# A change to a kernel

A Trainium2 kernel in Tile. Each change is traced through the code before it is run; then its result is given, and at the end why.

## The inputs

From the reference program:

~~~python
D_MODEL = 1024
BATCH = 1
SEQ = 512
DEPTH = 2
GRID_W = 64
CTX_LEN = 256
N_EVEN = (DEPTH + 1) // 2
N_ODD = DEPTH // 2
LAST_EVEN = (DEPTH - 1) - (DEPTH - 1) % 2
EPS = 1e-6
N_MOD = 9
D_FF = 2816
A_HEADS = D_MODEL // 256
A_HEAD_DIM = 64
A_V_DIM = 2 * A_HEAD_DIM
A_WIDTH = A_HEADS * A_V_DIM
Q_BLOCK = 128
ROPE_BASE = 10000.0
ROPE_FREQS = A_HEAD_DIM // 4
B_GROUPS = D_MODEL // 256
B_GROUP_CH = 128
B_WIDTH = B_GROUPS * B_GROUP_CH
B_CHUNK = 128
Q_COLS = A_HEADS * 2 * A_HEAD_DIM
K_COLS = A_HEADS * 2 * A_HEAD_DIM
V_COLS = A_HEADS * A_V_DIM
Z_COLS = 2 * B_WIDTH
IN_COLS = Q_COLS + K_COLS + V_COLS + Z_COLS
MIX_WIDTH = A_WIDTH + B_WIDTH
C_GROUPS = 4
C_GROUP_CH = D_MODEL // C_GROUPS
kernel_name = "hybrid_diffattn_gmlp_fnet_macaron_dit"
_first_inputs = setup_inputs
_narrow_inputs = setup_inputs
~~~

The reference program's inputs, by name, type and shape:

~~~text
x: float32 [1, 512, 1024]
c: float32 [1, 1024]
ctx: float32 [1, 256, 1024]
c_ctx: float32 [1024]
ada_w: float32 [2, 1024, 9216]
ada_b: float32 [2, 9216]
ffn_w_gu: float32 [2, 2, 1024, 5632]
ffn_w_down: float32 [2, 2, 2816, 1024]
mix_w_in: float32 [1, 1024, 2560]
mix_w_out: float32 [1, 1024, 1024]
diff_lambda: float32 [1, 4, 64]
diff_subln_g: float32 [1, 128]
sgu_norm_g: float32 [1, 4, 128]
sgu_norm_b: float32 [1, 4, 128]
sgu_w: float32 [1, 4, 128, 128]
sgu_b: float32 [1, 4, 128]
fourier_w_out: float32 [1, 1024, 1024]
fourier_b_out: float32 [1, 1024]
final_norm_g: float32 [1024]
~~~

## The kernel

This version passes the check below.

~~~python
from contextlib import ExitStack, contextmanager
from functools import partial
import numpy as np
import concourse.bass as bass
import concourse.tile as tile
from concourse import mybir
from concourse._compat import with_exitstack
from concourse.masks import make_identity
F32 = mybir.dt.float32
F32R = mybir.dt.float32r
BF16 = mybir.dt.bfloat16
AF = mybir.ActivationFunctionType
ALU = mybir.AluOpType
AX = mybir.AxisListType
PSUM = bass.MemoryType.PSUM
P = 128
D = 1024
KD = D // P
T = 512
TC = 256
DFF = 2816
NJ = DFF // P
NMOD = 9
EPS = 1e-6
LAM_INIT = 0.2
SLOTS, TEMPS, WEIGHTS, KEPT = 56, 7, 3, 3
TAIL_FIRST, TAIL_SPLIT = 6, 4
NORM_AT, MOD_AT = 2, 3
DOWN_AT = (0, 0, 0, 0, 3, 0)
ADA0 = dict(early=4, late=4, first_down=2, down=1, ctx=1)
ADA1 = dict(begin=2, end=20, a=2.2, b=3)
FILL = (1.3, 0.5)
EXPAND_AT = (0, 1, 2, 5)
OUT_W_AT = (2, 2, 3, 4, 5, 6, 7, 7)
@with_exitstack
def kernel_body(ctx, tc, a):
    nc = tc.nc
    cpool = ctx.enter_context(tc.tile_pool(name="cpool", bufs=1))
    spool = ctx.enter_context(tc.tile_pool(name="spool", bufs=SLOTS))
    wpool = ctx.enter_context(tc.tile_pool(name="wpool", bufs=WEIGHTS))
    pairs = ctx.enter_context(tc.tile_pool(name="pairs", bufs=2, space=PSUM))
    singles = ctx.enter_context(tc.tile_pool(name="singles", bufs=4, space=PSUM))
    tpool_ = ctx.enter_context(tc.tile_pool(name="tpool_", bufs=TEMPS))
    def slot(shape, dtype, name):
        return spool.tile(shape, dtype, tag="s", name=name)
    def temp(shape, dtype, name):
        return tpool_.tile(shape, dtype, tag="t", name=name)
    ident = cpool.tile([P, P], F32, name="ident")
    make_identity(nc, ident)
    ones_d = cpool.tile([P, P], F32, name="ones_d")
    warm = cpool.tile([P, 1], F32, name="warm")
    ones_e = cpool.tile([P, P], F32, name="ones_e")
    nc.vector.memset(ones_d, 1.0 / D)
    nc.vector.memset(ones_e, 1.0 / P)
    eps_t = cpool.tile([P, 1], F32, name="eps_t")
    nc.vector.memset(eps_t, EPS)
    eps_p = cpool.tile([P, P], F32, name="eps_p")
    nc.vector.memset(eps_p, EPS)
    NV = 2 * 72 + 8 + 8 + 1
    vecs = cpool.tile([P, NV], F32, name="vecs")
    ab = [vecs[:, l * 72:(l + 1) * 72] for l in range(2)]
    fb = vecs[:, 144:152]
    fng = vecs[:, 152:160]
    subg = vecs[:, 160:161]
    modx = [cpool.tile([P, 72], F32, name=f"modx{l}") for l in range(2)]
    modc = cpool.tile([P, 40], F32, name="modc")
    lam = cpool.tile([P, 1], F32, name="lam")
    g08 = cpool.tile([P, 1], F32, name="g08")
    mfb = cpool.tile([P, 8], F32, name="mfb")
    uid = [0]
    def nm(s):
        uid[0] += 1
        return f"{s}_{uid[0]}"
    DVE, ACT, SP = mybir.EngineType.DVE, mybir.EngineType.Activation, mybir.EngineType.SP
    def mark(*engines):
        traced = nc.cur_bb.bb.instructions
        return [next(i for i in reversed(traced) if i.engine == e) for e in engines or (DVE, ACT)]
    @contextmanager
    def behind(last):
        with ExitStack() as st:
            for i in last or ():
                st.enter_context(tc.issue_after(i))
            yield
    fill_in = []
    def bank(name):
        if fill_in:
            return fill_in[0]
        return singles.tile([P, 512], F32, tag="ps", name=nm(name))
    def banks(name):
        return pairs.tile([P, 2, 512], F32, tag="pp", name=nm(name))
    def halves(n, name):
        return [t[:, q:q + 256] for t in [bank(name) for _ in range(n // 2)] for q in (0, 256)]
    def ends(q, k, nk):
        return k == 0 and q % 2 == 0, k == nk - 1 and q % 2 == 1
    def split(src, shape, mk, name):
        hi = mk(shape, F32R, nm(name + "h"))
        lo = mk(shape, F32R, nm(name + "l"))
        nc.scalar.copy(hi, src)
        nc.vector.tensor_tensor(lo, src, hi.bitcast(F32), ALU.subtract)
        return hi, lo
    def load_w(src, shape, keep=False, pin=None):
        n = int(np.prod(shape[1:]))
        if keep:
            assert n <= 512
            raw = wpool.tile([P, 512], F32, tag="rk", name=nm("rk"), bufs=KEPT)
            wl = slot([P, 512], F32R, nm("ws"))
            wh = slot([P, 512], F32R, nm("ws"))
        else:
            wl = wpool.tile([P, 1024], F32R, tag="wl", name=nm("wl"))
            wh = wpool.tile([P, 1024], F32R, tag="wh", name=nm("wh"))
            raw = wpool.tile([P, 1024], F32, tag="raw", name=nm("raw"))
        out = []
        for t in (raw, wh, wl):
            t = t[:, :n]
            if len(shape) == 3:
                t = t.rearrange("p (k c) -> p k c", k=shape[1])
            out.append(t)
        raw, wh, wl = out
        nc.sync.dma_start(raw, src)
        nc.scalar.copy(wh, raw)
        with behind(pin):
            nc.vector.tensor_tensor(wl, raw, wh.bitcast(F32), ALU.subtract)
        return wh, wl
    def mm3(ps, w, x, first, last):
        nc.tensor.matmul(ps, w[0], x[0], start=first, stop=False)
        nc.tensor.matmul(ps, w[1], x[0], start=False, stop=False)
        nc.tensor.matmul(ps, w[0], x[1], start=False, stop=last)
    def rsqrt(v, w, eps=EPS, mk=None):
        r0 = (mk or temp)([P, w], F32, nm("r0"))
        va = temp([P, w], F32, nm("va"))
        sq = temp([P, w], F32, nm("rq"))
        nc.scalar.activation(r0, v, AF.Abs_reciprocal_sqrt, bias=eps_t)
        nc.vector.tensor_scalar(va, v, eps, None, ALU.add)
        nc.scalar.activation(sq, r0, AF.Square)
        nc.vector.scalar_tensor_tensor(sq, sq, -0.5, va, ALU.mult, ALU.mult)
        nc.vector.scalar_tensor_tensor(r0, sq, 1.5, r0, ALU.add, ALU.mult)
        return r0
    class Norm:
        def __init__(self, w):
            self.w, self.acc, self.last = w, None, None
        def add(self, x, last=False):
            sq = temp([P, self.w], F32, nm("sq"))
            nc.scalar.activation(sq, x, AF.Square)
            if self.acc is None:
                self.acc = sq
                nc.scalar.activation(warm, sq[:, 0:1], AF.Abs_reciprocal_sqrt, bias=eps_t)
            elif last:
                self.last = sq
            else:
                nc.vector.tensor_tensor(self.acc, self.acc, sq, ALU.add)
        def rstd(self, mk=None):
            ps = bank("nps")[:, :self.w]
            if self.last is not None:
                nc.tensor.matmul(ps, ones_d, self.acc, start=True, stop=False)
                nc.tensor.matmul(ps, ones_d, self.last, start=False, stop=True)
            else:
                nc.tensor.matmul(ps, ones_d, self.acc, start=True, stop=True)
            self.r = rsqrt(ps, self.w, mk=mk)
    def modulated(x, r, scale1, shift, hi, lo, w):
        t = temp([P, w], F32, nm("mt"))
        nc.vector.scalar_tensor_tensor(t, x, scale1, r, ALU.mult, ALU.mult)
        nc.scalar.activation(hi, t, AF.Identity, bias=shift)
        nc.vector.scalar_tensor_tensor(lo, t, shift, hi.bitcast(F32), ALU.add, ALU.subtract)
    class Ada:
        def __init__(self, pool, loaded=True):
            self.pool = pool
            self.cb = pool.tile([P, D], F32, tag="cb", name=nm("cb"), bufs=1)
            if loaded:
                nc.sync.dma_start(self.cb, a["cb"])
                nc.scalar.activation(self.cb, self.cb, AF.Silu)
            self.ccb = None
        def ctx(self):
            self.ccb = self.pool.tile([P, D], F32, tag="ccb", name=nm("ccb"), bufs=1)
            nc.sync.dma_start(self.ccb, a["ccb"])
            nc.scalar.activation(self.ccb, self.ccb, AF.Silu)
        def load(self, l, i):
            w = self.pool.tile([P, D], F32, tag="aw", name=nm("aw"))
            nc.sync.dma_start(w, a["adaT"][l, i])
            return w
        def dot(self, w, out, c):
            junk = self.pool.tile([P, D], BF16, tag="junk", name=nm("junk"), bufs=1)
            nc.vector.scalar_tensor_tensor(junk, w, 1.0, c, ALU.mult, ALU.mult, accum_out=out)
        def one(self, l, i, with_c=False):
            w = self.load(l, i)
            self.dot(w, modx[l][:, i:i + 1], self.cb)
            if with_c:
                self.dot(w, modc[:, i:i + 1], self.ccb)
        def fin(self, dst, l, j, k=None):
            s = slice(8 * j, 8 * j + 8) if k is None else slice(8 * j + k, 8 * j + k + 1)
            one = 1.0 if j in (1, 4, 7) else 0.0
            nc.vector.scalar_tensor_tensor(dst[:, s], dst[:, s], one, ab[l][:, s], ALU.add, ALU.add)
            if j in (2, 8):
                nc.vector.tensor_scalar(dst[:, s], dst[:, s], 0.5, None, ALU.mult)
    def col(m, j, k):
        return m[:, 8 * j + k:8 * j + k + 1]
    xs = [cpool.tile([P, T], F32, name=f"x{k}") for k in range(KD)]
    def hpair(k):
        return (slot([P, T], F32R, nm(f"hh{k}")), slot([P, T], F32R, nm(f"hl{k}")))
    def hview(h, s):
        return (h[0][:, s], h[1][:, s])
    SEG = [slice(0, 256), slice(256, 512)]
    FULL = slice(0, T)
    def residual(ps, xt, gt):
        nc.vector.scalar_tensor_tensor(xt, ps, gt, xt, ALU.mult, ALU.add)
    def down(wsrc, k0, nk, outs, hook=None):
        for m in range(KD):
            w = load_w(wsrc(m, k0, nk), [P, nk, P])
            for xt, yt, gt, wd in outs:
                ps = bank("dps")[:, :wd]
                for i in range(nk):
                    mm3(ps, (w[0][:, i], w[1][:, i]), yt(k0 + i), i == 0, i == nk - 1)
                residual(ps, xt(m), gt(m))
            if hook is not None:
                hook(m)
    def tail_w(wsrc, k0, nk):
        return [load_w(wsrc(m, k0, nk), [P, nk, P], True) for m in range(KD)]
    calls = [0]
    def down_tails(ws, k0, nk, tails, first=None):
        pending = late = None
        norm_at = DOWN_AT[calls[0]]
        calls[0] += 1
        for ti, (xt, yt, gt, wd, (each, rstd, end)) in enumerate(tails):
            if first is not None and first[ti] is not None:
                first[ti](pending[0])
                pending[1](0, TAIL_FIRST)
                late = partial(pending[1], TAIL_FIRST, KD)
                pending = None
                if len(first) > len(tails):
                    first[-1]()
            if pending is not None:
                late = partial(pending[1], TAIL_SPLIT, KD)
            for m0 in (0, 4):
                if m0 and ti == len(tails) - 1:
                    for m in range(4, KD):
                        ps = (bank("dps") if m < 6 else banks("dps")[:, 0])[:, :wd]
                        for i in range(nk):
                            mm3(ps, (ws[m][0][:, i], ws[m][1][:, i]), yt(k0 + i), i == 0, i == nk - 1)
                        residual(ps, xt(m), gt(m))
                        each(m)
                    if late is not None:
                        late()
                    break
                ps = halves(4, "dps")
                for i in range(nk):
                    for q in range(4):
                        w = ws[m0 + q]
                        mm3(ps[q], (w[0][:, i], w[1][:, i]), yt(k0 + i), *ends(q, i, nk))
                    if m0 == 0 and i == norm_at and pending is not None:
                        pending[0]()
                for q in range(4):
                    residual(ps[q], xt(m0 + q), gt(m0 + q))
                for q in range(4):
                    each(m0 + q)
                if m0 == 0 and pending is not None:
                    pending[1](0, TAIL_SPLIT)
            else:
                if late is not None:
                    late()
            pending = (rstd, end)
        return pending
    def kept(src):
        ws = [load_w(src[:, b * 4:b * 4 + 4], [P, 4, P], True) for b in range(2)]
        return lambda k: (ws[k // 4][0][:, k % 4], ws[k // 4][1][:, k % 4])
    def first_w(l, i):
        return [kept(a["wgu"][2 * l + i, j, q]) for j in range(2) for q in range(2)]
    def ffn(l, i, h, gate, tails, chunks, mid=None, ctx=None, extra=None, start=None, w1=None, ahead=None, between=None):
        li = 2 * l + i
        acts, actc = {}, {}
        def evac(g, u, wd, hi, lo):
            s = temp([P, wd], F32, nm("sil"))
            nc.scalar.activation(s, g, AF.Silu)
            p = temp([P, wd], F32, nm("prod"))
            nc.vector.tensor_tensor(p, s, u, ALU.mult)
            nc.scalar.copy(hi, p)
            nc.vector.tensor_tensor(lo, p, hi.bitcast(F32), ALU.subtract)
        def act_tiles(j):
            if j not in acts:
                acts[j] = (slot([P, T], F32R, nm("ah")), slot([P, T], F32R, nm("al")))
            return acts[j]
        def gu_x(j, w, sg, hook=None):
            wd = sg.stop - sg.start
            g = bank("g")[:, :wd]
            u = bank("u")[:, :wd]
            for o, ww in ((g, w[0]), (u, w[1])):
                for k in range(KD):
                    mm3(o, ww(k), hview(h[k], sg), k == 0, k == KD - 1)
                    if hook is not None and o is u and k == NORM_AT:
                        hook()
            hi, lo = act_tiles(j)
            evac(g, u, wd, hi[:, sg], lo[:, sg])
        pins = []
        def at_mid(mid, k):
            if k == MOD_AT:
                mid[0]()
                mid[1]()
                pins.extend(mark())
        def gu_first(nj, sg, weights, before=None, after=None):
            wd = sg.stop - sg.start
            if wd == T:
                o = [bank("gu") for _ in range(4)] + [t[:, b] for t in (banks("gu"), banks("gu")) for b in range(2)]
            else:
                o = halves(2 * nj, "gu")
            for k in range(KD):
                if before is not None:
                    before(k)
                w = weights(k)
                for i, ps in enumerate(o):
                    mm3(ps, w(i), hview(h[k], sg), *(ends(i, k, KD) if wd < T else (k == 0, k == KD - 1)))
                if after is not None:
                    after(k)
            for j in range(nj):
                hi, lo = act_tiles(j)
                evac(o[2 * j], o[2 * j + 1], wd, hi[:, sg], lo[:, sg])
        def gu_c(j, w, hook=None):
            b = bank("gc").rearrange("p (a t) -> p a t", a=2)
            for i, ww in enumerate(w):
                for k in range(KD):
                    mm3(b[:, i], ww(k), hcv(k), k == 0, k == KD - 1)
                    if hook is not None and i == 1 and k == NORM_AT:
                        hook()
            t = slot([P, 2, TC], F32R, nm("ac"))
            actc[j] = t
            evac(b[:, 0], b[:, 1], TC, t[:, 0], t[:, 1])
        def wgu(j):
            out = []
            for q in range(2):
                w = load_w(a["wgu"][li, j, q], [P, KD, P])
                out.append(lambda k, w=w: (w[0][:, k], w[1][:, k]))
            return out
        def wsrc(m, k0, nk):
            return a["wdn"][li, m][:, k0:k0 + nk]
        def hcv(k):
            return ctx["h"][k][:, 0], ctx["h"][k][:, 1]
        def yc(k):
            return actc[k][:, 0], actc[k][:, 1]
        if start is not None:
            gu_first(4, FULL, *start)
            j1 = 4
        else:
            def weights(k):
                return lambda i: w1[i](k)
            gu_first(2, SEG[0], weights, after=lambda k: at_mid(mid, k))
            gu_first(2, SEG[1], weights)
            j1 = 2
        last = len(chunks) - 1
        for ci, (c0, cn) in enumerate(chunks):
            if ci == last:
                with behind(mark(DVE, ACT, SP) if li == 0 else None):
                    ws = tail_w(wsrc, c0, cn)
            for j in range(max(j1, c0), c0 + cn):
                with behind(pins if j < 4 else None):
                    w = wgu(j)
                if j == NJ - 1:
                    if ctx is not None:
                        gu_c(j, w)
                    gu_x(j, w, SEG[0])
                    first = [None] * (len(tails) - 1) + [partial(gu_x, j, w, SEG[1])]
                    if between is not None:
                        first.append(between)
                else:
                    gu_x(j, w, FULL)
                    if ctx is not None and ci > 0:
                        gu_c(j, w)
                    first = None
                if j == NJ - 3:
                    wn = ahead()
                if extra is not None:
                    extra(j)
            if ci < last:
                outs = [(lambda m: xs[m], lambda k: acts[k], gate, T)]
                if ctx is not None and ci > 0:
                    outs.append((cx, yc, ctx["gate"], TC))
                down(wsrc, c0, cn, outs, hook=None if extra is None else lambda m: extra(ci, m))
            if ctx is not None and ci == 1:
                for b0, bn in chunks[:1]:
                    for j in range(b0, b0 + bn):
                        gu_c(j, wgu(j))
                        extra(-1)
                    down(wsrc, b0, bn, [(cx, yc, ctx["gate"], TC)])
        tl = []
        for kind, aft in tails:
            if kind == "ctx":
                tl.append((cx, yc, ctx["gate"], TC, aft))
            else:
                tl.append((lambda m, sg=kind: xs[m][:, sg], lambda k, sg=kind: hview(acts[k], sg), gate,
                           kind.stop - kind.start, aft))
        return down_tails(ws, *chunks[-1], tl, first), wn
    def next_h(l, js, segs):
        h = []
        tails = []
        for sg in segs:
            wd = sg.stop - sg.start
            n = Norm(wd)
            def each(m, n=n, sg=sg):
                n.add(xs[m][:, sg])
            def rstd(n=n):
                n.rstd()
            def end(a=0, b=KD, n=n, sg=sg, wd=wd):
                if not h:
                    h.extend(hpair(k) for k in range(KD))
                for k in range(a, b):
                    hi, lo = hview(h[k], sg)
                    modulated(xs[k][:, sg], n.r, col(modx[l], js + 1, k), col(modx[l], js, k), hi, lo, wd)
            tails.append((sg, (each, rstd, end)))
        return h, tails
    rtok = cpool.tile([P, 4, 2], F32, name="rtok")
    def fourier_h(segs):
        h = []
        tails = []
        for sg in segs:
            n = Norm(256)
            def scaled(a=0, b=KD, sg=sg):
                if not h:
                    h.extend(hpair(k) for k in range(KD))
                for k in range(a, b):
                    hi, lo = hview(h[k], sg)
                    s1 = col(modx[1], 4, k)
                    nc.scalar.activation(hi, xs[k][:, sg], AF.Copy, scale=s1)
                    nc.vector.scalar_tensor_tensor(lo, xs[k][:, sg], s1, hi.bitcast(F32), ALU.mult, ALU.subtract)
            def each(m, n=n, sg=sg, scaled=scaled):
                n.add(xs[m][:, sg])
                if sg.start:
                    scaled(m, m + 1)
            def rstd(n=n, sg=sg):
                ps = bank("nps")[:, :4]
                for i in range(2):
                    nc.tensor.matmul(ps[:, 2 * i:2 * i + 2], n.acc[:, i * P:i * P + P], ones_d[:, 0:2], start=True, stop=True)
                r = rsqrt(ps, 4)
                t0 = sg.start // P
                nc.vector.tensor_copy(rtok[:, t0:t0 + 2], r.rearrange("p (t c) -> p t c", t=2))
            def end(a=0, b=KD, sg=sg, scaled=scaled):
                if not sg.start:
                    scaled(a, b)
            tails.append((sg, (each, rstd, end)))
        return h, tails
    st0 = ExitStack()
    apool = st0.enter_context(tc.tile_pool(name="apool", bufs=2))
    crow = wpool.tile([P, D], F32, tag="raw", name="crow")[0:1]
    nc.sync.dma_start(crow, a["cb"][0:1])
    for k in range(KD):
        nc.sync.dma_start(xs[k], a["xT"][:, k])
    nc.sync.dma_start(vecs, a["vecs"])
    nc.scalar.activation(crow, crow, AF.Silu)
    ada = Ada(apool, False)
    cps = []
    for b in range(2):
        cps.append(bank("cb"))
        nc.tensor.matmul(cps[b], ones_d[0:1], crow[:, b * 512:b * 512 + 512], start=True, stop=True)
    nc.scalar.activation(warm[0:1], crow[:, 0:1], AF.Abs_reciprocal_sqrt, bias=eps_t[0:1])
    ps = bank("nps")
    sqs = []
    for k in range(KD):
        sqs.append(slot([P, T], F32, nm("sq")))
        nc.scalar.activation(sqs[k], xs[k], AF.Square)
        for o, i in ((k - 1, k),) * (k % 2) + ((k - 3, k - 1),) * (k % 4 == 3):
            nc.vector.tensor_tensor(sqs[o], sqs[o], sqs[i], ALU.add)
        if k % 4 == 3:
            nc.tensor.matmul(ps, ones_d, sqs[k - 3], start=k == 3, stop=k == 7)
    for b in range(2):
        nc.scalar.activation(ada.cb[:, b * 512:b * 512 + 512], cps[b], AF.Copy, scale=float(D))
    pins = {"sums": mark()}
    r0 = rsqrt(ps, T)
    pins["norm"] = mark()
    h = [hpair(k) for k in range(KD)]
    def start(k):
        with behind(pins["sums"] if k == 0 else pins["h"] if k == 1 else None):
            for j in (1, 0):
                ada.one(0, 8 * j + k)
                ada.fin(modx[0], 0, j, k)
        modulated(xs[k], r0, col(modx[0], 1, k), col(modx[0], 0, k), h[k][0], h[k][1], T)
        if k == 0:
            pins["h"] = mark()
    def start_w(k):
        with behind(pins["norm"] if k == 0 else pins["h"] if k < 3 else None):
            w = load_w(a["w0"][k], [P, 8, P], pin=pins["h"][:1] if k == 0 else None)
        return lambda i: (w[0][:, i], w[1][:, i])
    cxt = [slot([P, 2, TC], F32, f"cx{k}") for k in range(KD // 2)]
    def cx(m):
        return cxt[m // 2][:, m % 2]
    hc1 = []
    def ctx_h(js, norm, out, ks=range(KD)):
        for k in ks:
            t = slot([P, 2, TC], F32R, nm("hc"))
            out.append(t)
            modulated(cx(k), norm.r, col(modc, js + 1, k), col(modc, js, k), t[:, 0], t[:, 1], TC)
    def modulation(l, j, k, x=True, c=False):
        w = ada.load(l, 8 * j + k)
        for on, dst, src, layer in ((x, modx[l], ada.cb, l), (c, modc, ada.ccb, 0)):
            if on:
                ada.dot(w, dst[:, 8 * j + k:8 * j + k + 1], src)
                ada.fin(dst, layer, j, k)
    nc1 = Norm(TC)
    def ctx_load():
        with behind(mark(SP)):
            for k in range(KD // 2):
                nc.sync.dma_start(cxt[k], a["cxT"][:, 2 * k:2 * k + 2])
            ada.ctx()
    def ctx_add(k):
        for q in range(2):
            nc1.add(cx(2 * k + q))
    def modulations(js, c):
        return [((1 + c) * 1.1, partial(modulation, 0, j, k, c=c)) for j in js for k in range(KD)]
    jobs = [(0, ctx_load)] + modulations([2], True)
    jobs += [(0.7, partial(ctx_add, k)) for k in range(KD // 2)]
    jobs.append((1, nc1.rstd))
    for k in range(KD):
        jobs += [(1.1, partial(modulation, 0, j, k, False, True)) for j in (1, 0)]
        jobs.append((0.8, partial(ctx_h, 0, nc1, hc1, [k])))
    rest = modulations([3, 4], True) + modulations([5, 6, 7, 8], False)
    jobs += rest
    budget = [0]
    def some(us):
        budget[0] += us
        while jobs and budget[0] >= jobs[0][0]:
            c, f = jobs.pop(0)
            budget[0] -= c
            with behind(mark(DVE, ACT, SP) if len(jobs) < len(rest) or not rest else None):
                f()
    def extra0(j, m=None):
        if j == 7 and m is None and len(jobs) > 90:
            while jobs[0][0] > 1.5 or not jobs[0][0]:
                jobs.pop(0)[1]()
        if m is None:
            some(ADA0["ctx"] if j < 0 else ADA0["early"] if j < 8 else ADA0["late"])
        else:
            some(ADA0["first_down"] if j == 0 else ADA0["down"])
        if j == 0 and m == KD - 1:
            while len(jobs) > len(rest):
                jobs.pop(0)[1]()
            budget[0] = 0
    h2, tails = next_h(0, 3, SEG)
    hc2 = []
    nctx = Norm(TC)
    tails.insert(0, ("ctx", (lambda m: nctx.add(cx(m)), lambda: nctx.rstd(slot), lambda a=0, b=KD: None)))
    srcs = [a["wk"][0], a["wq"][0], a["wu"][0], a["wu"][1]]
    ws = []
    def mix_w(n):
        while len(ws) < n:
            ws.append(kept(srcs[len(ws)]))
    mid, _ = ffn(0, 0, h, lambda m: col(modx[0], 2, m), tails, [(0, 8), (8, 5), (13, 5), (18, 4)],
              ctx={"h": hc1, "gate": lambda m: col(modc, 2, m)}, extra=extra0, start=(start_w, start), ahead=lambda: None,
              between=lambda: mix_w(4))
    some(999)
    st0.close()
    stq = ExitStack()
    qpool = stq.enter_context(tc.tile_pool(name="qpool", bufs=4))
    st1 = ExitStack()
    gpool = st1.enter_context(tc.tile_pool(name="gpool", bufs=1))
    lt = gpool.tile([P, 2, 64], F32, name="lt")
    ls = gpool.tile([P, 2], F32, name="ls")
    lamv = gpool.tile([P, 256], F32, name="lamv")
    nc.sync.dma_start(lamv, a["lam"])
    lv = lamv.rearrange("p (a b d) -> p a b d", a=2, b=2)
    nc.vector.tensor_tensor(lt, lv[:, :, 0], lv[:, :, 1], ALU.mult)
    nc.vector.tensor_reduce(ls, lt, AX.X, ALU.add)
    nc.scalar.activation(ls, ls, AF.Exp)
    nc.vector.tensor_tensor(lam, ls[:, 1:2], ls[:, 0:1], ALU.subtract)
    nc.vector.tensor_scalar(lam, lam, -LAM_INIT, None, ALU.add)
    nc.vector.tensor_scalar(g08, subg, 1.0 - LAM_INIT, None, ALU.mult)
    def token_major(wname, outs_x, outs_c, c0, pin=None, pre=(), hook=None):
        for kp in range(KD // 2):
            if kp < len(pre):
                w = pre[kp]
            else:
                with behind(pin):
                    w = load_w(a[wname][:, 2 * kp:2 * kp + 2, c0:c0 + 512], [P, 2, 512])
            for q in range(2):
                k = 2 * kp + q
                st = [(o, (h2[k][0][:, t * P:t * P + P], h2[k][1][:, t * P:t * P + P]))
                      for t, o in enumerate(outs_x)]
                st += [(o, (hc2[k][:, 0, t * P:t * P + P], hc2[k][:, 1, t * P:t * P + P]))
                       for t, o in enumerate(outs_c)]
                for o, s in st:
                    nc.tensor.matmul(o, s[0], w[0][:, q], start=k == 0, stop=False)
                    nc.tensor.matmul(o, s[0], w[1][:, q], start=False, stop=False)
                    nc.tensor.matmul(o, s[1], w[0][:, q], start=False, stop=k == KD - 1)
            if hook is not None:
                hook(kp)
    def rotated(f, later=False):
        sw = temp([P, T], F32, nm("qs"))
        for b in range(0, P, 64):
            nc.sync.dma_start(sw[b:b + 32], f[b + 32:b + 64])
            nc.sync.dma_start(sw[b + 32:b + 64], f[b:b + 32])
        nc.vector.tensor_tensor(f, f, rc, ALU.mult)
        nc.vector.tensor_tensor(sw, sw, rsn, ALU.mult)
        nc.vector.tensor_tensor(f, f, sw, ALU.add)
        if later:
            return f
        return split(f, [P, T], slot, "rot")
    def proj(w, x, width):
        ps = bank("pj")[:, :width]
        for k in range(KD):
            mm3(ps, w(k), x(k), k == 0, k == KD - 1)
        return ps
    def weights(src):
        w = load_w(src, [P, KD, P])
        return lambda k: (w[0][:, k], w[1][:, k])
    def ctx_keys(w):
        ctx_evac(proj(w, lambda k: (hc2[k][:, 0], hc2[k][:, 1]), TC))
    def ctx_evac(ps):
        if len(kc) % 2 == 0:
            kraw.append(slot([P, 2, TC], F32, nm("kraw")))
        nc.scalar.copy(kraw[-1][:, len(kc) % 2], ps)
        kc.append(None)
        if len(kc) % 2 == 0:
            kc[-1] = kc[-2] = split(kraw[-1], [P, 2, TC], slot, "kc") if len(kc) == 2 else kraw[-1]
    def key_evac(f, ps):
        nc.scalar.copy(f, ps)
    def query_evac(f, ps):
        nc.scalar.activation(f, ps, AF.Copy, scale=64 ** -0.5)
    def gelu_evac(f, ps):
        nc.scalar.activation(f, ps, AF.Gelu_apprx_tanh)
    qf, kf, kc, kraw = [], [], [], []
    mix_w(4)
    rc = gpool.tile([P, T], F32, name="rope_c")
    rsn = gpool.tile([P, T], F32, name="rope_s")
    nc.sync.dma_start(rc, a["rope_c"])
    nc.sync.dma_start(rsn, a["rope_s"])
    fs = [slot([P, T], F32, nm("qf")) for _ in ws]
    for si, sg in enumerate(SEG):
        o = halves(4, "pj")
        for k in range(KD):
            for q in range(4):
                mm3(o[q], ws[q](k), hview(h2[k], sg), *ends(q, k, KD))
            if si == 0 and k == 2:
                mid[0]()
                mid[1]()
                pin1 = mark()
        for f, ps, ev in zip(fs, o, (key_evac, query_evac, gelu_evac, gelu_evac)):
            ev(f[:, sg], ps)
    ctx_h(3, nctx, hc2)
    kf.append(rotated(fs[0]))
    qf.append(rotated(fs[1]))
    ut = fs[2:]
    ctx_keys(ws[0])
    ng = gpool.tile([P, 512], F32, name="ng")
    nb = gpool.tile([P, 512], F32, name="nb")
    nc.sync.dma_start(ng, a["sgu_g"])
    nc.sync.dma_start(nb, a["sgu_b"])
    sgub = slot([P, 4, P], F32, "sgub")
    nc.sync.dma_start(sgub, a["sgu_bias"].rearrange("p (g c) -> p g c", g=4))
    pv = [bank("vg") for _ in range(4)]
    token_major("wg", pv, [], 0, pin1)
    stats = gpool.tile([P, 16, 6], F32, name="stats")
    mv = gpool.tile([P, 16, 2], F32, name="mv")
    vgs = []
    for t in range(4):
        v = slot([P, 512], F32, nm("vg"))
        nc.scalar.activation(v, pv[t], AF.Gelu_apprx_tanh)
        vgs.append(v)
        for g in range(4):
            nc.vector.bn_stats(stats[:, 4 * t + g], v[:, g * P:g * P + P])
            nc.vector.bn_aggr(mv[:, 4 * t + g], stats[:, 4 * t + g])
    for g in range(2, 4):
        ps = proj(weights(a["wu"][g]), lambda k: h2[k], T)
        ut.append(slot([P, T], F32, f"ut{g}"))
        gelu_evac(ut[g], ps)
    rs = rsqrt(mv[:, :, 1], 16)
    vg = []
    for t in range(4):
        for g in range(4):
            i = 4 * t + g
            nc.vector.tensor_scalar(vgs[t][:, g * P:g * P + P], vgs[t][:, g * P:g * P + P],
                                    mv[:, i, 0:1], rs[:, i:i + 1], ALU.subtract, ALU.mult)
        nc.vector.tensor_tensor(vgs[t], vgs[t], ng, ALU.mult)
        nc.vector.tensor_tensor(vgs[t], vgs[t], nb, ALU.add)
        vg.append(split(vgs[t], [P, 512], slot, "vg"))
    yb = []
    def mixing():
        wsg = load_w(a["sgu_w"], [P, 4, P])
        for g in range(4):
            ps = bank("mx").rearrange("p (n c) -> p n c", n=4)
            s = slice(g * P, g * P + P)
            for n in range(4):
                nc.tensor.matmul(ps[:, n], vg[n][0][:, s], wsg[0][:, g], start=True, stop=False)
                nc.tensor.matmul(ps[:, n], vg[n][0][:, s], wsg[1][:, g], start=False, stop=False)
                nc.tensor.matmul(ps[:, n], vg[n][1][:, s], wsg[0][:, g], start=False, stop=True)
            y = slot([P, 4, P], F32, nm("yg"))
            nc.vector.tensor_tensor(y, ps, sgub[:, g].unsqueeze(1).to_broadcast([P, 4, P]), ALU.add)
            yv = y.rearrange("p n c -> p (n c)")
            nc.vector.tensor_tensor(yv, yv, ut[g], ALU.mult)
            yb.append(split(yv, [P, T], slot, "yb"))
    for hd in range(1, 4):
        w = weights(a["wk"][hd])
        f = (slot if hd > 1 else temp)([P, T], F32, nm("kf"))
        key_evac(f, proj(w, lambda k: h2[k], T))
        kf.append(rotated(f, hd > 1))
        ctx_keys(w)
        f = (slot if hd > 1 else temp)([P, T], F32, nm("qf"))
        query_evac(f, proj(weights(a["wq"][hd]), lambda k: h2[k], T))
        qf.append(rotated(f, hd > 1))
        if hd == 2:
            mixing()
    wv = [load_w(a["wv"][:, 2 * kp:2 * kp + 2], [P, 2, 512]) for kp in range(2)]
    queues = [nc.gpsimd, nc.sync]
    def rows(dst, b, src, m):
        queues.append(queues.pop(0))
        queues[1].dma_start(dst[64 * b:64 * b + 64].bitcast(F32), src[64 * m:64 * m + 64].bitcast(F32))
    qs, ks = [], []
    def expand(hd):
        q2, k2 = [], []
        if hd > 1:
            kf[hd] = split(kf[hd], [P, T], slot, "rot")
        if hd == 2:
            kc[2] = kc[3] = split(kc[2], [P, 2, TC], slot, "kc")
        if hd > 1:
            qf[hd] = split(qf[hd], [P, T], slot, "rot")
        c = [slot([P, 2, TC], F32R, nm("c2")) for _ in range(2)]
        for i in range(2):
            for m in range(2):
                for b in range(2):
                    rows(c[i][:, m], b, kc[hd][i][:, hd % 2], m)
        for m in range(2):
            k = [slot([P, T], F32R, nm("k2")) for _ in range(2)]
            for i in range(2):
                for b in range(2):
                    rows(k[i], b, kf[hd][i], m)
            k2.append((k, (c[0][:, m], c[1][:, m])))
        for m in range(2):
            q = qpool.tile([P, T], F32R, tag="q", name=nm("q2"))
            for b in range(2):
                rows(q, b, qf[hd][b], m)
            q2.append(q)
        qs.append(q2)
        ks.append(k2)
    def expansions(kp):
        if kp < 2:
            expand(kp)
    v3 = banks("v")
    pvx = [bank("v") for _ in range(4)] + [v3[:, 0], v3[:, 1]]
    token_major("wv", pvx[:4], pvx[4:], 0, pre=wv, hook=expansions)
    vt = [slot([P, 512], F32, nm("v")) for _ in pvx]
    for i, (t, p) in enumerate(zip(vt, pvx)):
        (nc.vector.tensor_copy if i % 2 else nc.scalar.copy)(t, p)
    st1.close()
    st2 = ExitStack()
    tpool = st2.enter_context(tc.tile_pool(name="tpool", bufs=2))
    o = bank("o")
    tps = [bank("tp").rearrange("p (k c) -> p k c", k=4) for _ in range(2)]
    fill_in.append(bank("fill"))
    ya = []
    e2 = []
    wtail = []
    def wo(m):
        return load_w(a["wo"][m][:, 0:4], [P, 4, P])
    def filler():
        w = wo(0)
        for m in range(KD):
            wn = wo(m + 1) if m + 1 < KD else None
            ps = bank("fl")
            for k in range(4):
                mm3(ps, (w[0][:, k], w[1][:, k]), yb[k], k == 0, k == 3)
                yield 0.65
            residual(ps, xs[m], col(modx[0], 5, m))
            for i in range(KD):
                if OUT_W_AT[i] == m:
                    with behind(mark()):
                        wtail.append(load_w(a["wo"][i][:, 4:8], [P, 4, P], True))
            yield -1
            w = wn
    todo = filler()
    debt = [0.0]
    def fill(us):
        debt[0] += us
        while debt[0] > 0:
            t = next(todo, None)
            if t is None or t < 0:
                return t is not None
            debt[0] -= t
    class Step:
        def __init__(self, hd, qt):
            self.hd, self.qt = hd, qt
        def scores(self):
            hd, cols = self.hd, slice(self.qt * P, self.qt * P + P)
            self.mx = [tpool.tile([P, 1], F32, tag=f"mx{m}", name=nm("mx")) for m in range(2)]
            self.sm = tpool.tile([P, 2], F32, tag="sm", name=nm("sm"))
            self.p = []
            sc = []
            for m in range(2):
                t = banks("sc").rearrange("p b n -> p (b n)")[:, :768]
                q = qs[hd][m][:, cols]
                kx, kctx = ks[hd][m]
                for i in range(2):
                    nc.tensor.matmul(t[:, 0:512], q, kx[i], start=i == 0, stop=i == 1)
                    nc.tensor.matmul(t[:, 512:768], q, kctx[i], start=i == 0, stop=i == 1)
                sc.append(t)
            for m in range(2):
                nc.vector.tensor_reduce(self.mx[m], sc[m], AX.X, ALU.max, negate=True)
            for m in range(2):
                p = tpool.tile([P, 768], F32, tag=f"p{m}", name=nm("p"), bufs=2)
                nc.scalar.activation(p, sc[m], AF.Exp, bias=self.mx[m],
                                     accum_out=self.sm[:, m:m + 1])
                self.p.append(p)
            sm = self.sm
            self.c = tpool.tile([P, 2], F32, tag="c", name=nm("c"))
            nc.vector.reciprocal(self.c[:, 0:1], sm[:, 1:2])
            nc.vector.scalar_tensor_tensor(self.c[:, 0:1], self.c[:, 0:1], sm[:, 0:1], lam, ALU.mult, ALU.mult)
            nc.vector.tensor_tensor(self.c[:, 1:2], sm[:, 0:1], sm[:, 0:1], ALU.mult)
            if self.qt == 0:
                e2.append(temp([P, 4, P], F32, nm("e2")))
            self.e2 = e2[-1]
            nc.scalar.activation(self.e2[:, self.qt], eps_p, AF.Copy, scale=self.c[:, 1:2])
        def difference(self):
            p = self.p
            nc.vector.scalar_tensor_tensor(p[0], p[1], self.c[:, 0:1], p[0], ALU.mult, ALU.add)
        def transposed(self, at, b, nk):
            tp = tps[b // 4]
            c = self.qt % 2 * P
            for kk in range(nk):
                nc.tensor.transpose(tp[:, kk], self.p[0][:, (b + kk) * P:(b + kk + 1) * P], ident)
            for i in range(0, nk, 2):
                if b == 0:
                    nc.scalar.copy(at[(b + i) // 2][:, :, c:c + P], tp[:, i:i + 2])
                else:
                    nc.vector.tensor_copy(at[(b + i) // 2][:, :, c:c + P], tp[:, i:i + 2])
    def head_norm(o, hd):
        sq = temp([P, T], F32, nm("osq"))
        nc.scalar.activation(sq, o, AF.Square)
        n = tps[1].rearrange("p k c -> p (k c)")
        nc.tensor.matmul(n, ones_e, sq, start=True, stop=False)
        for qt in range(4):
            nc.tensor.matmul(n[:, qt * P:qt * P + P], e2[hd][:, qt], ident, start=False, stop=qt == 3)
        r = temp([P, T], F32, nm("hr"))
        nc.scalar.activation(r, n, AF.Ln)
        nc.scalar.activation(r, r, AF.Exp, scale=-0.5)
        y = temp([P, T], F32, nm("ya"))
        va = temp([P, T], F32, nm("hv"))
        nc.scalar.activation(va, n, AF.Copy, scale=-0.5)
        nc.scalar.activation(sq, r, AF.Square)
        nc.vector.tensor_tensor(va, va, sq, ALU.mult)
        nc.vector.scalar_tensor_tensor(y, o, g08, r, ALU.mult, ALU.mult)
        nc.vector.scalar_tensor_tensor(y, va, 1.5, y, ALU.add, ALU.mult)
        ya.append(split(y, [P, T], slot, "ya"))
    steps = [Step(hd, qt) for hd in range(4) for qt in range(4)]
    tc.keep_in_program_order(nc.scalar.preload_act_table_set("natural_log_exp_and_others"))
    at = None
    def values(hd, half):
        es = slice(hd * P, hd * P + P)
        oh = o[:, half * 256:half * 256 + 256]
        for kk in range(6):
            nc.tensor.matmul(oh, vt[kk][:, es], at[kk // 2][:, kk % 2], start=kk == 0, stop=kk == 5)
        if half == 1:
            head_norm(o, hd)
    for s in range(len(steps) + 2):
        if s < len(steps):
            steps[s].scores()
            for hd in range(2, 4):
                if s == EXPAND_AT[hd]:
                    expand(hd)
        if 0 < s <= len(steps):
            steps[s - 1].difference()
        if s % 2 == 1 and s > 2:
            values((s - 3) // 4, (s - 3) % 4 // 2)
            fill(FILL[1])
        else:
            fill(FILL[0])
        if 0 < s <= len(steps):
            prev = steps[s - 1]
            if s % 2 == 1:
                at = [slot([P, 2, 256], F32, nm("at")) for _ in range(3)]
            prev.transposed(at, 0, 4)
            prev.transposed(at, 4, 2)
    while fill(1000):
        pass
    fill_in.clear()
    st2.close()
    stq.close()
    st3 = ExitStack()
    apool = st3.enter_context(tc.tile_pool(name="apool1", bufs=2))
    ymix = yb + ya
    h3, tails = next_h(0, 6, SEG)
    def out_src(wname):
        return lambda m, k0, nk: a[wname][m][:, k0:k0 + nk]
    def out_tails(ws, ys, gate, tails):
        tl = [(lambda m, sg=sg: xs[m][:, sg], lambda k, sg=sg: hview(ys[k], sg), gate, sg.stop - sg.start, aft)
              for sg, aft in tails]
        return down_tails(ws, 4, 4, tl)
    w1 = first_w(0, 1)
    mid = out_tails(wtail, ymix, lambda m: col(modx[0], 5, m), tails)
    chunks = [(0, 6), (6, 6), (12, 6), (18, 4)]
    jobs.extend((1.1, partial(modulation, 1, j, k)) for j in range(NMOD) for k in range(KD))
    budget[0] = 0
    h4, tails = next_h(1, 0, SEG)
    rest = []
    def extra1(j, m=None):
        nonlocal ada
        if j == ADA1["begin"] and m is None:
            with behind(mark()):
                ada = Ada(apool)
        elif m is None and ADA1["begin"] < j < ADA1["end"]:
            some(ADA1["a"])
    def extra2(j, m=None):
        if m is None and j < ADA1["end"]:
            some(ADA1["b"])
    mid, w1 = ffn(0, 1, h3, lambda m: col(modx[0], 8, m), tails, chunks, mid=mid, w1=w1,
                  ahead=lambda: first_w(1, 0), extra=extra1)
    def dft_tables():
        return load_w(a["dft_c"], [P, 512], True), [load_w(a["dft_t"][:, t], [P, 512], True) for t in range(4)]
    h5, tails = fourier_h(SEG)
    mid, (tc_, tt) = ffn(1, 0, h4, lambda m: col(modx[1], 2, m), tails, chunks, mid=mid, w1=w1, ahead=dft_tables, extra=extra2)
    some(999)
    st3.close()
    st4 = ExitStack()
    fpool = st4.enter_context(tc.tile_pool(name="fpool", bufs=1))
    dc = fpool.tile([P, KD], F32, name="dc")
    ds = fpool.tile([P, 4], F32, name="ds")
    dcs = fpool.tile([P, 4, 2], F32, name="dcs")
    dch, dcl = (fpool.tile([P, KD], F32R, name=n) for n in ("dch", "dcl"))
    dsh, dsl = (fpool.tile([P, 4], F32R, name=n) for n in ("dsh", "dsl"))
    alt = fpool.tile([P, 2], F32R, name="alt")
    def constant():
        nc.vector.memset(alt.bitcast(F32), 0.0)
        nc.vector.memset(dcs, 0.0)
        nc.vector.tensor_scalar(dc, modx[1][:, 24:32], float(T) ** 0.5, None, ALU.mult)
        nc.vector.tensor_tensor(ds, dc[:, 0::2], dc[:, 1::2], ALU.add)
        for src, hi, lo in ((dc, dch, dcl), (ds, dsh, dsl)):
            nc.vector.tensor_copy(hi, src)
            nc.vector.tensor_tensor(lo, src, hi.bitcast(F32), ALU.subtract)
        nc.vector.tensor_copy(alt[:, 0:1], tc_[0][:, 128:129].bitcast(F32))
        ps = bank("dc")[:, :4]
        for kt in range(2):
            cs = slice(256 * kt, 256 * kt + P)
            mm3(ps, (tc_[0][:, cs], tc_[1][:, cs]), (dch[:, kt::2], dcl[:, kt::2]), kt == 0, kt == 1)
        nc.vector.tensor_copy(dcs[:, :, 0], ps)
    gh = [[None] * 4 for _ in range(4)]
    ny = fpool.tile([P, 4, 2, 4], F32R, name="ny")
    for t0, g in [(t0, g) for t0 in (0, 2) for g in range(4)]:
        if 2 * t0 + g in (4, 5):
            ps = banks("G")[:, :, :256]
        else:
            ps = bank("G").rearrange("p (t c) -> p t c", t=2)
        for t in range(2):
            ts_ = slice((t0 + t) * P, (t0 + t) * P + P)
            for kt in range(2):
                hk = h5[2 * g + kt]
                cs = slice(256 * kt, 256 * kt + 256)
                nc.tensor.matmul(ps[:, t], hk[0][:, ts_], tc_[0][:, cs], start=kt == 0, stop=False)
                nc.tensor.matmul(ps[:, t], hk[0][:, ts_], tc_[1][:, cs], start=False, stop=False)
                nc.tensor.matmul(ps[:, t], hk[1][:, ts_], tc_[0][:, cs], start=False, stop=kt == 1)
        pair = [slot([P, 2, 256], F32R, nm("gt")) for _ in range(2)]
        for t in range(2):
            rt = rtok[:, t0 + t, 0:1]
            nc.scalar.activation(pair[0][:, t], ps[:, t], AF.Copy, scale=rt)
            nc.vector.scalar_tensor_tensor(pair[1][:, t], ps[:, t], rt, pair[0][:, t].bitcast(F32),
                                           ALU.mult, ALU.subtract)
            gh[t0 + t][g] = (pair[0][:, t], pair[1][:, t])
        for q in range(2):
            nc.vector.tensor_copy(ny[:, t0:t0 + 2, q, g], pair[q][:, :, 128].bitcast(F32))
        if t0 == 0 and g == 0:
            constant()
            mid[0]()
            mid[1]()
    COS, SIN = slice(0, 258), slice(256, 512)
    pn = bank("pn")[0:4, :258]
    for t in range(4):
        mm3(pn, (ny[:, t, 0], ny[:, t, 1]), (tt[t][0][:, COS], tt[t][1][:, COS]), t == 0, t == 3)
        if t == 0:
            for d in (dsh, dsl):
                nc.tensor.matmul(pn[:, 0:2], d, alt, start=False, stop=False)
    fn = fpool.tile([4, 512], F32, name="fn")
    nc.vector.tensor_copy(fn[:, 0:257], pn[:, 0:257])
    nc.vector.tensor_copy(fn[:, 511:256:-1], pn[:, 1:256])
    fnh = fpool.tile([4, 512], F32R, name="fnh")
    fnl = fpool.tile([4, 512], F32R, name="fnl")
    nc.scalar.copy(fnh, fn)
    nc.vector.tensor_tensor(fnl, fn, fnh.bitcast(F32), ALU.subtract)
    for k in range(KD):
        nc.vector.tensor_tensor(mfb[:, k:k + 1], col(modx[1], 5, k), fb[:, k:k + 1], ALU.mult)
    yf = []
    for g in range(4):
        e = bank("E")
        od = bank("O")
        for dst, c0, cols in ((e[:, :258], 0, COS), (od[:, :256], 128, SIN)):
            for t in range(4):
                mm3(dst, (gh[t][g][0][:, c0:c0 + P], gh[t][g][1][:, c0:c0 + P]),
                    (tt[t][0][:, cols], tt[t][1][:, cols]), t == 0, t == 3)
        ob = temp([P, 256], F32, nm("ob"))
        nc.scalar.copy(ob, od[:, :256])
        nc.vector.memset(ob[0:1], 0.0)
        for tl, (f, r) in enumerate(((ALU.subtract, ALU.add), (ALU.add, ALU.subtract))):
            y = slot([P, T], F32, nm("yf"))
            nc.vector.tensor_tensor(y[:, 0:257:256], e[:, 0:257:256], dcs[:, g], ALU.add)
            nc.vector.tensor_tensor(y[:, 1:256], e[:, 1:256], ob[:, 1:256], f)
            nc.vector.tensor_tensor(y[:, 511:256:-1], e[:, 1:256], ob[:, 1:256], r)
            hi, lo = split(y, [P, T], slot, "yf")
            if tl == 1:
                nc.sync.dma_start(hi[0:1].bitcast(F32), fnh[g:g + 1].bitcast(F32))
                nc.sync.dma_start(lo[0:1].bitcast(F32), fnl[g:g + 1].bitcast(F32))
            yf.append((hi, lo))
    ws = tail_w(out_src("wf"), 4, 4)
    h6, tails = next_h(1, 6, SEG)
    down(lambda m, k0, nk: a["wf"][m][:, k0:k0 + nk], 0, 4,
         [(lambda m: xs[m], lambda k: yf[k], lambda m: col(modx[1], 5, m), T)],
         hook=lambda m: nc.scalar.activation(xs[m], xs[m], AF.Identity, bias=mfb[:, m:m + 1]))
    w1 = first_w(1, 1)
    mid = out_tails(ws, yf, lambda m: col(modx[1], 5, m), tails)
    tails = []
    for sg in SEG:
        n = Norm(256)
        def each(m, n=n, sg=sg):
            n.add(xs[m][:, sg], m == KD - 1 and sg.stop == T)
        def end(a0=0, b0=KD, n=n, sg=sg):
            ot = []
            for k in range(a0, b0, 2):
                t = slot([P, 2, 256], F32, nm("out"))
                for q in range(2):
                    nc.scalar.activation(t[:, q], xs[k + q][:, sg], AF.Copy, scale=fng[:, k + q:k + q + 1])
                ot.append(t)
            for i, t in enumerate(ot):
                for q in range(2):
                    nc.vector.tensor_tensor(t[:, q], t[:, q], n.r, ALU.mult)
                k = a0 + 2 * i
                if i == 0 and a0 == 0 and sg.stop == T:
                    for q in range(2):
                        nc.sync.dma_start(a["out"][:, k + q, sg], t[:, q])
                else:
                    nc.sync.dma_start(a["out"][:, k:k + 2, sg], t)
        tails.append((sg, (each, n.rstd, end)))
    last = ffn(1, 1, h6, lambda m: col(modx[1], 8, m), tails, chunks, mid=mid, w1=w1, ahead=lambda: None)[0]
    last[0]()
    last[1]()
    st4.close()
def _tables():
    t = np.arange(T)
    inv = (np.float32(10000.0) ** (-np.arange(16, dtype=np.float32) / np.float32(16))).astype(np.float32)
    ang = np.stack([(t // 64)[:, None] * inv, (t % 64)[:, None] * inv], axis=1).astype(np.float32)
    c, s = np.cos(ang), np.sin(ang)
    rc = np.zeros((2, 2, 2, 16, T), np.float32)
    rs = np.zeros((2, 2, 2, 16, T), np.float32)
    for ax in range(2):
        for hf in range(2):
            rc[:, hf, ax] = c[:, ax].T
            rs[:, hf, ax] = s[:, ax].T * (-1 if hf == 0 else 1)
    ch = np.arange(256)
    dc = np.zeros((256, 256))
    dc[:, 0:128] = np.cos(2 * np.pi * (np.outer(ch, np.arange(128)) % 256) / 256)
    dc[:, 128] = np.cos(np.pi * (ch % 2))
    dc[:, 129:256] = np.sin(2 * np.pi * (np.outer(ch, np.arange(1, 128)) % 256) / 256)
    dc /= 16.0
    ph = 2 * np.pi * (np.outer(t, np.arange(257)) % T) / T
    dt = np.concatenate([np.cos(ph), np.sin(ph[:, 1:256])], axis=1) / np.sqrt(float(T))
    return {
        "rope_c": rc.reshape(P, T), "rope_s": rs.reshape(P, T),
        "dft_c": np.ascontiguousarray(dc.astype(np.float32).reshape(2, P, 256).transpose(1, 0, 2).reshape(P, 512)),
        "dft_t": np.ascontiguousarray(dt.astype(np.float32).reshape(4, P, T).transpose(1, 0, 2)),
    }
def _layout(x, c, ctx, c_ctx, ada_w, ada_b, ffn_w_gu, ffn_w_down, mix_w_in, mix_w_out, diff_lambda,
            diff_subln_g, sgu_norm_g, sgu_norm_b, sgu_w, sgu_b, fourier_w_out, fourier_b_out, final_norm_g):
    ct = np.ascontiguousarray
    def rows(w):
        return w.reshape(-1, P, w.shape[-1]).transpose(1, 0, 2)
    def tiles(w):
        k, m = w.shape
        return w.reshape(k // P, P, m // P, P).transpose(2, 1, 0, 3)
    def wide(v):
        return np.broadcast_to(v.reshape(1, -1), (P, v.size))
    o = {}
    o["xT"] = rows(x[0].T)
    o["cxT"] = rows(ctx[0].T)
    o["cb"] = wide(c[0])
    o["ccb"] = wide(c_ctx)
    o["adaT"] = ada_w.transpose(0, 2, 1).reshape(2, 72, P, D)
    o["vecs"] = np.concatenate(
        [ada_b[0].reshape(72, P).T, ada_b[1].reshape(72, P).T, fourier_b_out[0].reshape(8, P).T,
         final_norm_g.reshape(8, P).T, diff_subln_g[0].reshape(1, P).T], axis=1)
    o["lam"] = wide(diff_lambda[0])
    gu = ffn_w_gu.reshape(4, KD, P, 2, NJ, P)
    o["wgu"] = gu.transpose(0, 4, 3, 2, 1, 5)
    o["w0"] = gu[0][:, :, :, :4].transpose(0, 1, 3, 2, 4).reshape(KD, P, 8, P)
    dn = ffn_w_down.reshape(4, NJ, P, KD, P)
    o["wdn"] = dn.transpose(0, 3, 2, 1, 4)
    w = mix_w_in[0]
    def halves(w):
        return w.reshape(D, 8, 2, 2, 16).transpose(0, 1, 3, 2, 4).reshape(D, 512)
    o["wq"] = tiles(halves(w[:, 0:512]))
    o["wk"] = tiles(halves(w[:, 512:1024]))
    o["wv"] = rows(w[:, 1024:1536])
    o["wu"] = tiles(w[:, 1536:2048])
    o["wg"] = rows(w[:, 2048:2560])
    mo = mix_w_out[0]
    o["wo"] = tiles(np.concatenate([mo[512:], mo[:512]], axis=0))
    perm = []
    for g in range(4):
        perm += [256 * g + i for i in range(128)]
        perm += [256 * g + 128] + [256 * g + 256 - i for i in range(1, 128)]
    o["wf"] = tiles(fourier_w_out[0][perm])
    o["sgu_w"] = sgu_w[0].transpose(2, 0, 1)
    o["sgu_g"] = wide(sgu_norm_g[0])
    o["sgu_b"] = wide(sgu_norm_b[0])
    o["sgu_bias"] = wide(sgu_b[0])
    return {k: ct(v) for k, v in o.items()}
def kernel(**inputs):
    import concourse.bacc as _bacc
    import concourse.tile as _tile
    from concourse.bass_utils import run_bass_kernel_spmd as _run
    nc = _bacc.Bacc("TRN2", target_bir_lowering=False, num_devices=1)
    arrays = _layout(**{k: np.asarray(v) for k, v in inputs.items()})
    arrays.update(_tables())
    aps = {}
    for name, v in arrays.items():
        aps[name] = nc.dram_tensor(f"in_{name}", v.shape, mybir.dt.from_np(v.dtype), kind="ExternalInput").ap()
    aps["out"] = nc.dram_tensor("out_dram", (P, KD, T), F32, kind="ExternalOutput").ap()
    with _tile.TileContext(nc) as tc:
        kernel_body(tc, aps)
    r = _run(nc, [{f"in_{k}": v for k, v in arrays.items()}], core_ids=[0])
    got = r.results[0]["out_dram"]
    return np.ascontiguousarray(got.transpose(2, 1, 0).reshape(1, T, D))
~~~

## The check

Each version is built for the chip and then run in the instruction-level simulator with its race detector on. The run must end, and the outputs must be finite and agree with the reference within bounds. A version can fail by a data race, a semaphore race, a deadlock, NaN or inf, wrong values, a read of memory that it has not written, or a refusal by the build. The simulator fills memory that was never written with NaN and refuses most reads of bytes that still belong to an earlier tile. Tile gives a tile its slot at its first write; tiles of one tag take their slots in the order in which the code first writes them, while other ready work may be reordered; a deadlock over slots is found when the kernel is built.

## Change 1, to the kernel above

~~~diff
--- before.py
+++ after.py
@@ -178,8 +178,8 @@
             nc.sync.dma_start(w, a["adaT"][l, i])
             return w
         def dot(self, w, out, c):
-            junk = self.pool.tile([P, D], BF16, tag="junk", name=nm("junk"), bufs=1)
-            nc.vector.scalar_tensor_tensor(junk, w, 1.0, c, ALU.mult, ALU.mult, accum_out=out)
+            junk = self.pool.tile([P, 1], F32, tag="junk", name=nm("junk"), bufs=1)
+            nc.vector.scalar_tensor_tensor(junk.to_broadcast([P, D]), w, 1.0, c, ALU.mult, ALU.mult, accum_out=out)
         def one(self, l, i, with_c=False):
             w = self.load(l, i)
             self.dot(w, modx[l][:, i:i + 1], self.cb)
@@ -434,7 +434,7 @@
             tails.append((sg, (each, rstd, end)))
         return h, tails
     st0 = ExitStack()
-    apool = st0.enter_context(tc.tile_pool(name="apool", bufs=2))
+    apool = st0.enter_context(tc.tile_pool(name="apool", bufs=3))
     crow = wpool.tile([P, D], F32, tag="raw", name="crow")[0:1]
     nc.sync.dma_start(crow, a["cb"][0:1])
     for k in range(KD):
~~~

### Trace

1. The hunks, in order.
 - `Ada.dot`: tag `junk` (`bufs=1`) shrinks from `[P, D]` BF16, 2048 B per partition, to `[P, 1]` F32, 4 B. The out operand becomes `junk.to_broadcast([P, D])`. `w`, `c` and `accum_out=out` stay.
 - `apool` of `st0` goes from `bufs=2` to `bufs=3`. Only tag `aw` takes the pool default, since `cb`, `ccb` and `junk` carry `bufs=1`. `apool1` keeps 2. No PSUM bank or explicit semaphore is touched.

2. Shapes of the new operand. `w` is `[P, 1024]` F32, `c` is `ada.cb` or `ada.ccb`, `[P, 1024]` F32, and the output is now `[P, 1024]` with step 0 in the free dimension. The instruction promises 1024 output elements per partition and produces 1024, so the exact write count that the Trainium skill's page on DVE operands and state demands is met. Dim 0 still steps one row over 128 partitions; the later step is 0 elements, so no address leaves the 4-byte tile.

3. Could repeated writes to one address harm a value? The warning on a destination naming an element more than once is about one DMA. This write is by VectorE into SBUF. Which of the 1024 products stays in `junk` matters only if something reads `junk`; no line does. The value wanted goes to `accum_out=out`, for example `modx[l][:, i:i + 1]`, a different tile. The sum is of ALU results, not of a read-back of `junk`. Its dtype is F32 as before, and the output moves from BF16 to F32, so no lower-precision write appears.

4. Does the call build? `to_broadcast` is already applied to a view in `sgub[:, g].unsqueeze(1).to_broadcast([P, 4, P])`, there as an input. Here it is called on the tile itself, and on an output. Tiles answer view methods directly elsewhere (`hi.bitcast(F32)`, `lamv.rearrange(...)`). The Trainium skill does not say that a step-0 VectorE output is refused. This stays a small residual risk.

5. Overwrites of `junk`. Trip 1, `start(0)`, j=1: `dot` writes junk and `modx[0][:, 8]`. Then j=0 writes junk again and column 0. A middle `modulation(0, 2, k, c=True)` does two dots, one with `cb` and one with `ccb`. The last is column 71. All junk writers are VectorE, and Tile tracks write-after-write over the one slot. The accumulator column is read by `fin`, whose dependence is on `dst[:, s]`, unchanged.

6. Slots of `aw`. Loads 0, 1, 2 now take three slots; load 3 waits for the release of load 0, whose readers are one or two `dot` calls issued just after it. Before, load 2 waited so. Can the `issue_after` edges close a cycle? They run from later traced instructions to earlier ones, and one more slot removes waits rather than adding them. `ada.load` fills all of `[P, D]` by DMA before any dot. No cycle follows.

7. Space, per partition, small tiles rounded to 32 B.
 - `cpool`: 4×512 for the square constants, 4×32 for `warm`, `eps_t`, `lam`, `g08`, 672 for `vecs`, 576 for `modx`, 160 for `modc`, 32 for `mfb`, 16384 for `xs`, 32 for `rtok`: 20032.
 - `spool`: 56×2048 = 114688.
 - `wpool`: 9×4096 + 3×2048 = 43008.
 - `tpool_`: 7×2048 = 14336.
 - Common total: 192064.
 - New `apool`: 4096 + 4096 + 3×4096 + 32 = 20512, so 212576. The old one was 18432.
 The limit is about 208 KiB, leaving about 250 B. That is tight, so the phase peak of the passing kernel is compared: `qpool` 4×2048 = 8192 with `tpool` open, `p0` and `p1` at 2×2×3072 = 12288, and `mx0`, `mx1`, `sm`, `c` at 8×32 = 256, gives 20736, total 212800. Without rounding the two are 20484 and 20528. Either way the attention phase already needs more, and `st0.close()` precedes `qpool`, so the new phase fits.

8. `apool1` under `st3` uses the same `dot`; its `junk` shrinks, and it holds `cb`, two `aw` slots and junk: 12320 B. `stq.close()` and `st2.close()` come before it. No fault here.

9. Weighing. No race, cycle, unwritten read or altered value was found, and space closes on the `qpool` plus `tpool` peak. The riskiest new access is the step-0 output of `scalar_tensor_tensor`; its value is never read, and the line that keeps the result right is `accum_out=out`. The forecast is a pass, with a builder refusal of that output as the remaining doubt.

Verdict before the run: it passes the check (chance of passing: 88 in 100).

### Result

The version was refused by the build.

~~~text
AssertionError: TensorScalarPtr output 0 (junk_39_187): the access pattern [[1, 128], [0, 1024]] ([step, count] pairs, steps in elements) names some elements more than once. No semaphore wait can go between two writes of one instruction, and bass does not define which of them stays (an accumulating DMA loses additions). Name each element once, or split the instruction into several, each waiting for the one before to complete.
  line 305, in gu_first: before(k)
  line 468, in start: ada.one(0, 8 * j + k)
  line 185, in one: self.dot(w, modx[l][:, i:i + 1], self.cb)
  line 182, in dot: nc.vector.scalar_tensor_tensor(junk.to_broadcast([P, D]), w, 1.0, c, ALU.mult, ALU.mult, accum_out=out)
~~~

## Trying a fix

The message rejects output 0 of the `scalar_tensor_tensor` in `Ada.dot`, the tile `junk_39_187`: its pattern `[[1, 128], [0, 1024]]` names one element of each partition 1024 times. That pattern comes from the changed line `junk.to_broadcast([P, D])` over a `[P, 1]` tile; that nobody reads `junk` does not excuse it. The product needs 1024 distinct elements per partition. Restoring the BF16 tile inside `apool` beside three `aw` slots gives 8192 + 12288 + 2048 = 22528 B, and 192064 + 22528 = 214592 exceeds the limit of about 212,800. A repair that keeps the three `aw` slots can instead use 2048 B already reserved. Tag `t` of `tpool_` has slots of exactly that size, and its allocation does not grow. Writing over `w` would harm the second dot of `modulation`. `dot` is the only printed place with a broadcast output.

~~~diff
--- before.py
+++ after.py
@@ -179,6 +179,6 @@
             return w
         def dot(self, w, out, c):
-            junk = self.pool.tile([P, 1], F32, tag="junk", name=nm("junk"), bufs=1)
-            nc.vector.scalar_tensor_tensor(junk.to_broadcast([P, D]), w, 1.0, c, ALU.mult, ALU.mult, accum_out=out)
+            junk = temp([P, D], BF16, nm("junk"))
+            nc.vector.scalar_tensor_tensor(junk, w, 1.0, c, ALU.mult, ALU.mult, accum_out=out)
         def one(self, l, i, with_c=False):
             w = self.load(l, i)
~~~

Each output element is named once, and `junk` leaves `apool`, whose three `aw` slots stay: 192064 + 20480 = 212544 B, below the attention phase's total. The new risk is a deadlock over the seven slots of tag `t`. At a dot the code holds at most a norm's `acc` or `r`, or the first `r0`, so one short-lived tile more fits. Long-held norm tiles already outlive many later temps. The remaining doubt is an ordering edge between first writes. Chance of passing: 88 in 100.

The patched version passed the check.

The run confirms that an output naming each element once is accepted, that the third `aw` slot fits and that one more user of tag `t` causes no deadlock; the patched version was not run on a chip. It cures the fault. It gives up the 4-byte `junk`: the product now takes one of the seven slots that `evac` and `Norm` also use. Tag `rk` of `wpool` has 2048 B slots too; that place was not tried.

## Why change 1 failed

The rule that decides the case comes from the message: an output of an instruction may name each element only once, because no semaphore wait can go between two writes of one instruction. It holds whether or not the tile is read. Before the change the output was `junk` as a full `[P, D]` BF16 tile with step 1, so every product had its own element. The build refuses the pattern itself, before any schedule or data matters.

On a chip. The build refuses this version, so no program exists and nothing reaches a chip.

The trace in hindsight. Step 4 went wrong. It asked whether the call builds, then rested on `sgub[:, g].unsqueeze(1).to_broadcast([P, 4, P])`, which is an input. A source may repeat an element, so that line says nothing about an output. It left the point as "a small residual risk", which treats the lack of a known refusal as near-permission.

Step 3 had the relevant rule in hand and set it aside with "is about one DMA". The page's wording is indeed about a DMA, but its reason, that no wait fits between two writes of one DMA, is the one that the message gives for two writes of one instruction. The step tested whether the value is read, not whether the operand is legal.

Step 9 did name this output as the riskiest access, yet the forecast stayed at 88. The space sums of step 7 hold (212576 against 212800), and the patched version, with three `aw` slots and no `junk` in `apool`, ran within the same space.

To carry over. When a change alters the access pattern of an output, write out its [step, count] pairs: a pattern that names an element more than once, as a step of 0 with a count above 1 does, is refused by this builder even if the tile is never read, and a broadcast input elsewhere is no precedent.
